# A change to a kernel

A Trainium2 kernel in raw Bass. Each change is traced through the code before it is run; then its result is given, and at the end why.

## The inputs

From the reference program:

~~~python
D_MODEL = 1024
BATCH = 1
SEQ = 1024
DEPTH = 1
F32 = jnp.float32
N_META = 16
EPS = 1e-5
ROPE_THETA = 500000.0
ATT_HEADS = 8
ATT_KV_HEADS = 2
ATT_HEAD_DIM = 64
ATT_WIDTH = ATT_HEADS * ATT_HEAD_DIM
IDX_HEADS = 8
IDX_DIM = 32
IDX_SCALE = (IDX_DIM ** -0.5) * (IDX_HEADS ** -0.5)
TOPK_MAX = 256
Q_BLOCK = 128
HG_HEADS = 4
HG_DK = 128
HG_DV = 128
HG_KWIDTH = HG_HEADS * HG_DK
HG_WIDTH = HG_HEADS * HG_DV
HG_CHUNK = 64
N_EXPERTS = 32
TOP_K = 4
D_FF = 1024
SWIGLU_LIMIT = 7.0
SWIGLU_ALPHA = 1.702
MOE_BLOCK = 128
IN_SPLITS = (ATT_WIDTH, ATT_KV_HEADS * ATT_HEAD_DIM, ATT_KV_HEADS * ATT_HEAD_DIM,
             IDX_HEADS * IDX_DIM, IDX_DIM, IDX_HEADS,
             HG_KWIDTH, HG_KWIDTH, HG_WIDTH, HG_WIDTH, D_MODEL, D_MODEL)
IN_COLS = sum(IN_SPLITS)
kernel_name = "hybrid_dsa_hgrn2_moe_meta"
_drawn_inputs = setup_inputs
def setup_inputs(seed: int = 0) -> dict:
    key = jax.random.key(seed)
    ks = jax.random.split(key, 20)
    D = D_MODEL
    def nrm(k, shape, scale):
        return jax.random.normal(k, shape, F32) * scale
    return {
        "x": nrm(ks[0], (BATCH, SEQ, D), 1.0),
        "meta_tokens": nrm(ks[1], (N_META, D), 1.0),
        "attn_norm_g": 1.0 + nrm(ks[2], (DEPTH, D), 0.01),
        "w_in": nrm(ks[3], (DEPTH, D, IN_COLS), D ** -0.5),
        "hgrn_norm_g": 1.0 + nrm(ks[4], (DEPTH, HG_WIDTH), 0.01),
        "w_up_attn": nrm(ks[5], (DEPTH, ATT_WIDTH, D), ATT_WIDTH ** -0.5),
        "w_up_hgrn": nrm(ks[6], (DEPTH, HG_WIDTH, D), HG_WIDTH ** -0.5),
        "w_out": nrm(ks[7], (DEPTH, D, D), D ** -0.5),
        "hgrn_lb_logits": nrm(ks[8], (DEPTH + 1, HG_KWIDTH), 0.5),
        "ffn_norm_g": 1.0 + nrm(ks[9], (DEPTH, D), 0.01),
        "router_w": nrm(ks[10], (DEPTH, D, N_EXPERTS), D ** -0.5),
        "router_b": nrm(ks[11], (DEPTH, N_EXPERTS), 0.01),
        "w_gate": nrm(ks[12], (DEPTH, N_EXPERTS, D, D_FF), D ** -0.5),
        "b_gate": nrm(ks[13], (DEPTH, N_EXPERTS, D_FF), 0.01),
        "w_up": nrm(ks[14], (DEPTH, N_EXPERTS, D, D_FF), D ** -0.5),
        "b_up": nrm(ks[15], (DEPTH, N_EXPERTS, D_FF), 0.01),
        "w_down": nrm(ks[16], (DEPTH, N_EXPERTS, D_FF, D), D_FF ** -0.5),
        "b_down": nrm(ks[17], (DEPTH, N_EXPERTS, D), 0.01),
        "final_norm_g": 1.0 + nrm(ks[18], (D,), 0.01),
    }
def setup_inputs(seed=0):
    import zlib
    import numpy as np
    out = dict(_drawn_inputs(seed))
    spreads = {}
    factors = {'hgrn_norm_g': 2.882, 'b_gate': 8.0, 'b_up': 8.0, 'b_down': 8.0, 'final_norm_g': 5.808}
    for name, (base, spread) in spreads.items():
        noise = np.random.default_rng([zlib.crc32(name.encode()), seed]).standard_normal(out[name].shape)
        drawn = base * np.exp(spread * noise) if base else spread * noise
        out[name] = __import__('jax').numpy.asarray(drawn.astype(out[name].dtype))
    for name, factor in factors.items():
        out[name] = (out[name] * factor).astype(out[name].dtype)
    return out
~~~

## The kernel

This version passes the check below. Parts that the changes do not touch are left out, as marked.

~~~python
from contextlib import ExitStack
import numpy as np
import concourse.bass as bass
from concourse import mybir
# ... lines 5 to 10 stand in the diff
P = 128
D = 1024
KT = D // P
# ... lines 14 to 16 left out
LP = NT * P
# ... lines 18 to 30 left out
HGW = HG_HEADS * HG_D
# ... lines 32 to 38 left out
ATT_SCALE = float(HD) ** -0.5
# ... lines 40 to 46 left out
N_EXP = 32
TOP = 4
HALF = 80
ITEM = 2 * HALF
MORE = TOP * L // ITEM
ITEMS = N_EXP + MORE
# ... lines 53 to 59 left out
def rope_tables():
    pos = np.arange(LP, dtype=np.float32)
    parts = []
    for rot, heads in ((ROT, QK_HEADS), (IROT, IDX_HEADS + 1)):
# ... lines 64 to 66 left out
        for f in (np.cos, np.sin):
            parts.append(np.tile(f(ang).astype(np.float32), (1, heads)))
    return np.concatenate(parts, axis=1)
class Chain:
    def __init__(self, eng, sem, base=0):
        self.eng, self.sem, self.base, self.n = eng, sem, base, 0
    def link(self, ins):
# ... lines 74 to 85 stand in the diff
        ms = sb("p_ms", [P, NT])
        rms = sb("p_rms", [P, NT])
        rstd = sb("p_rstd", [P, NT])
        xn = sb("p_xn", [P, 2, D])
        xnT = sb("p_xnT", [P, KT, LP])
        w = sb("p_w", [P, 2, KT, CW])
        NB = 6
        stage = sb("p_stage", [P, NB, CW])
        tp = ctx.enter_context(nc.psum_tensor("p_tp", [P, 2, 512], F32))
        acc = ctx.enter_context(nc.psum_tensor("p_acc", [P, NB, 512], F32))
# ... lines 96 to 103 left out
        s_xn = sem("p_xn_ready")
# ... lines 105 to 107 left out
        s_w = [sem(f"p_w_landed{b}") for b in range(2)]
# ... lines 109 to 114 left out
        block = ctx.enter_context(nc.Block())
        @block.sync
        def _(sp):
# ... lines 118 to 141 left out
        def _(pool):
            pool.dma_start(w[:, 0, :, :], w_in[:, :, 0:CW]).then_inc(s_w[0], 16)
            pool.dma_start(w[:, 1, :, :], w_in[:, :, CW:2 * CW]).then_inc(s_w[1], 16)
            with pool.Fori(1, CHUNKS // 2) as c2:
                for u in range(2):
                    pool.wait_ge(s_mm, (c2 - 1) * (2 * NT) + (u + 1) * NT)
                    pool.dma_start(w[:, u, :, :], w_in[:, :, bass.ds(c2 * (2 * CW) + u * CW, CW)]).then_inc(s_w[u], 16)
        @block.scalar
        def _(act):
# ... lines 151 to 172 left out
        def _(dve):
# ... lines 174 to 201 left out
        def _(pe):
# ... lines 203 to 214 left out
            with pe.Fori(0, CHUNKS // 2) as c2:
                for u in range(2):
                    pe.wait_ge(s_w[u], c2 * 16 + 16)
                    for t in range(NT):
# ... lines 219 to 226 left out
                        for k in range(KT):
# ... lines 228 to 241 stand in the diff
        t2 = sb("a_t2", [P, 4, (IDX_HEADS + 1) * IROT // 2])
# ... lines 243 to 276 left out
        s_dv = sem("a_dve_chain")
# ... lines 278 to 294 left out
        block = ctx.enter_context(nc.Block())
# ... lines 296 to 299 left out
        def _(sp):
# ... lines 301 to 320 left out
        def _(pool):
            pool.memset(start[:, :], 0.0).then_inc(s_mask, 1)
            pool.wait_ge(s_mask, 1)
            pool.affine_select(out=start[:, ZW:], in_=start[:, ZW:], compare_op=ALU.is_ge, fill=MASKED,
                               base=0, pattern=[[-1, P]], channel_multiplier=1).then_inc(s_mask, 1)
# ... lines 326 to 420 left out
            def take_rows(i):
                act.wait_ge(s_t, number["q", i] + 1)
                act.copy(qT[:, i % 2, :, :], ps_t[:, :].rearrange("p (m t) -> p m t", m=4)).then_inc(s_te, 1)
                act.wait_ge(s_t, number["k", i] + 1)
                act.copy(keyT[:, i * P:(i + 1) * P], ps_t[:, 0:P])
                act.copy(iqT[:, i % 2, :, :], ps_t[:, P:3 * P].rearrange("p (m t) -> p m t", m=2))
                act.copy(ikT[:, i * P:(i + 1) * P], ps_t[:, 3 * P:4 * P]).then_inc(s_te, 1)
# ... lines 428 to 463 left out
        def _(pe):
# ... lines 465 to 467 left out
            def turn_rows(i):
# ... lines 469 to 492 left out
            def logits(i, h):
# ... lines 494 to 539 left out
BL = 32
# ... lines 541 to 553 stand in the diff
        ones = sb("g_run", [P, HGW])
# ... lines 555 to 558 left out
        sg = sb("g_sg", [P, HGW])
# ... lines 560 to 588 left out
        s_dv = sem("g_dve_chain")
# ... lines 590 to 597 left out
        s_b = sem("g_b_ready")
# ... lines 599 to 602 left out
        s_a = sem("g_pairs_ready")
# ... lines 604 to 615 left out
        block = ctx.enter_context(nc.Block())
        @block.sync
        def _(sp):
            sp.dma_start(lb_rows[:, :], io["hgrn_lb_logits"].rearrange("r (h d) -> (r h) d", d=P)).then_inc(s_lb, 16)
            sp.dma_start(g_bc[:, :], io["hgrn_norm_g"].partition_broadcast(P)).then_inc(s_gb, 16)
            with sp.Fori(0, NT) as i:
                rows = bass.ds(i * P, P)
# ... lines 623 to 632 left out
        def _(pool):
            pool.memset(ones[:, :], 1.0).then_inc(s_cst, 1)
            pool.memset(cmask[:, :, :], 0.0).then_inc(s_cst, 1)
            pool.memset(state[:, 0, :], 0.0).then_inc(s_st0, 1)
            pool.wait_ge(s_cst, 2)
            pool.memset(blocks(ones[:, :])[:, :, 0:1], 0.0).then_inc(s_cst, 1)
            for j in range(NB4):
                pool.wait_ge(s_cst, 3 + j)
                pool.affine_select(out=cmask[BL * j:BL * (j + 1), :, :], in_=cmask[BL * j:BL * (j + 1), :, :],
                                   compare_op=ALU.is_gt, fill=1.0, base=0, pattern=[[0, HG_HEADS], [-1, BL]],
                                   channel_multiplier=1).then_inc(s_cst, 1)
# ... lines 644 to 720 left out
        def _(act):
# ... lines 722 to 751 left out
        def _(pe):
# ... lines 753 to 755 left out
            with pe.Fori(0, NT) as i:
# ... lines 757 to 785 left out
                for j in range(NB4):
                    r = slice(BL * j, BL * (j + 1))
                    pe.wait_ge(s_s, i * NB4 + j) if j else pe.wait_ge(s_st0, 1)
                    for h in range(HG_HEADS):
                        c = slice(h * P, (h + 1) * P)
                        pe.matmul(ps_o[r, c], qs[:, h * P + j * BL:h * P + (j + 1) * BL], state[:, j, c],
                                  start=True, stop=False)
# ... lines 793 to 805 stand in the diff
        wo = sb("m_wo", [P, KT, D])
        wr = sb("m_wr", [P, KT, N_EXP])
        rb = sb("m_rb", [P, N_EXP])
        g_bc = sb("m_g_bc", [P, D])
        br = sb("m_br", [P, 2, HGW])
        brT = sb("m_brT", [P, 2, KH, P])
        gate = sb("m_gate", [P, 2, D])
        eg = sb("m_eg", [P, 2, D])
        mixa = sb("m_mixa", [P, D])
        mix = sb("m_mix", [P, D])
        mixT = sb("m_mixT", [P, KT, P])
        hin = sb("m_hin", [P, D])
        h2 = sb("m_h2", [P, D])
# ... lines 819 to 824 stand in the diff
        ps_u = banks("m_ps_u", 4)
        ps_t = banks("m_ps_t", 1)
        ps_o = banks("m_ps_o", 2)
        s_w = sem("m_weights_landed")
# ... lines 829 to 831 left out
        s_bt = sem("m_branches_turned")
        s_bte = sem("m_branches_taken")
        s_u = sem("m_branch_products_ready")
        s_eg = sem("m_exp_gates_ready")
        s_dv = sem("m_dve_chain")
# ... lines 837 to 843 left out
        s_var = sem("m_variance_ready")
# ... lines 845 to 850 stand in the diff
        s_lg = sem("m_logits_ready")
# ... lines 852 to 865 left out
        def rows(i):
            return bass.ds(i * P, P)
        block = ctx.enter_context(nc.Block())
        @block.sync
        def _(sp):
            sp.dma_start(g_bc[:, :], io["ffn_norm_g"].partition_broadcast(P)).then_inc(s_w, 16)
            sp.dma_start(rb[:, :], io["router_b"].partition_broadcast(P)).then_inc(s_w, 16)
            sp.dma_start(wa[:, :, :], io["w_up_attn"][0].rearrange("(k p) n -> p k n", p=P)).then_inc(s_w, 16)
            sp.dma_start(wh[:, :, :], io["w_up_hgrn"][0].rearrange("(k p) n -> p k n", p=P)).then_inc(s_w, 16)
            sp.dma_start(wo[:, :, :], io["w_out"][0].rearrange("(k p) n -> p k n", p=P)).then_inc(s_w, 16)
            sp.dma_start(wr[:, :, :], io["router_w"][0].rearrange("(k p) n -> p k n", p=P)).then_inc(s_w, 16)
            def load(i):
                sp.wait_ge(s_bt, 2 * i)
                sp.dma_start(br[:, 0, :], scr["att"][rows(i), :]).then_inc(s_br, 16)
                sp.dma_start(br[:, 1, :], scr["hgr"][rows(i), :]).then_inc(s_br, 16)
                sp.wait_ge(s_eg, i)
                sp.dma_start(gate[:, :, :], scr["proj"][rows(i), C_GA:IN_COLS].rearrange("p (g c) -> p g c", g=2)
                             ).then_inc(s_gate, 16)
            def residual(i):
                sp.wait_ge(s_h2, i)
                sp.dma_start(hin[:, :], scr["h"][rows(i), :]).then_inc(s_h, 16)
# ... lines 887 to 894 stand in the diff
            sp.wait_ge(s_h2s, 16 * NT)
            sp.wait_ge(s_xns, 16 * NT)
            sp.wait_ge(s_lgs, 16 * NT)
        @block.tensor
        def _(pe):
            def branches(i):
                for j in range(2):
                    pe.wait_ge(s_br, 32 * i + 32)
                    pe.wait_ge(s_bte, 2 * i + j)
                    for k in range(KH):
                        last = pe.transpose(ps_b[:, 0, k * P:(k + 1) * P], br[:, j, k * P:(k + 1) * P], ident[:, :])
                    last.then_inc(s_bt, 1)
# ... lines 907 to 945 left out
        def _(act):
            def branches(i):
# ... lines 948 to 950 left out
                for j in range(2):
                    act.wait_ge(s_bt, 2 * i + (j + 1))
                    act.wait_ge(s_u, i)
                    act.copy(brT[:, j, :, :], ps_b[:, 0, :].rearrange("p (k t) -> p k t", t=P)).then_inc(s_bte, 1)
            def project(i):
# ... lines 956 to 962 left out
                act.activation(sq[:, :], h2[:, :], ACT.Square, accum_out=st[:, 0:1]).then_inc(s_ssq, 1)
                act.wait_ge(s_var, i + 1)
                act.activation(st[:, 2:3], st[:, 1:2], ACT.Ln).then_inc(s_ac, 1)
                act.wait_ge(s_ac, i + 1)
                act.activation(st[:, 3:4], st[:, 2:3], ACT.Exp, scale=-0.5).then_inc(s_rs, 1)
            def route(i):
                for n in range(2):
                    act.wait_ge(s_xt, 2 * i + (n + 1))
                    act.wait_ge(s_lg, i)
                    act.copy(xT[:, 4 * n:4 * n + 4, :],
                             ps_t[:, 0, :].rearrange("p (k t) -> p k t", t=P)).then_inc(s_xte, 1)
            skewed(act, (branches, project, route))
        @block.vector
        def _(dve):
# ... lines 977 to 988 left out
            def residual(i):
# ... lines 990 to 993 left out
                dve.tensor_tensor(h2[:, :], hin[:, :], ps_o[:, :, :].rearrange("p n c -> p (n c)"),
                                  ALU.add).then_inc(s_h2, 1)
# ... lines 996 to 1005 stand in the diff
                dve.tensor_tensor(lgt[:, 0, :], ps_t[:, 0, 0:N_EXP], rb[:, :], ALU.add).then_inc(s_lgb, 1)
# ... lines 1007 to 1017 stand in the diff
        topf = sb("r_topf", [P, NT, 8])
        gate = sb("r_gate", [P, NT, TOP])
        gsum = sb("r_gsum", [P, 2, NT])
# ... lines 1021 to 1027 stand in the diff
        ones = sb("r_ones", [P, P])
        pick = sb("r_pick", [P, TOP, NT, N_EXP])
# ... lines 1030 to 1044 left out
        s_dv = sem("r_dve_chain")
        s_sh = sem("r_gates_shifted")
        s_ge = sem("r_gates_exp")
        s_gate = sem("r_gates_ready")
        s_m = sem("r_chosen_ready")
# ... lines 1050 to 1054 left out
        block = ctx.enter_context(nc.Block())
        @block.sync
        def _(sp):
            sp.dma_start(lg[:, :, :], scr["logits"].rearrange("(t p) e -> p t e", p=P)).then_inc(s_lg, 16)
            sp.wait_ge(s_gate, 1)
            sp.dma_start(scr["gate"].rearrange("(t p) c -> p t c", p=P), gate[:, :, :]).then_inc(s_st, 16)
            sp.wait_ge(s_slot, 1)
            sp.dma_start(scr["slot"].rearrange("(t p) c -> p t c", p=P), slots_i[:, :, :]).then_inc(s_st, 16)
            sp.wait_ge(s_st, 32)
        @block.gpsimd
        def _(pool):
# ... lines 1066 to 1068 left out
            pool.dma_start(scr["token"][0:n * P, :].rearrange("(p n) o -> p (n o)", p=P), zero[:, 0:n]).then_inc(s_z, 16)
            ch.link(pool.iota(token[:, :], [[P, NT]], base=0, channel_multiplier=1))
# ... lines 1071 to 1077 stand in the diff
            ch.link(pool.memset(before[:, :], 1.0))
            pool.affine_select(out=before[:, :], in_=before[:, :], compare_op=ALU.is_gt, fill=0.0, base=0,
                               pattern=[[1, P]], channel_multiplier=-1)
# ... lines 1081 to 1092 left out
        def _(dve):
# ... lines 1094 to 1150 left out
            ch.link(dve.tensor_tensor(slots[:, :, :], slots[:, :, :], prod[:, :, 0:TOP], ALU.add))
            dve.tensor_copy(slots_i[:, :, :], slots[:, :, :]).then_inc(s_slot, 1)
            one = [1, MORE, N_EXP]
# ... lines 1154 to 1160 stand in the diff
        def _(act):
            act.wait_ge(s_sh, 1)
            act.activation(gate[:, :, :], gate[:, :, :], ACT.Exp).then_inc(s_ge, 1)
        @block.tensor
        def _(pe):
            pe.wait_ge(s_m, 1)
            w = NT * N_EXP
            pe.matmul(rank[:, 0:w], before[:, :], chosen[:, :, :].rearrange("p t e -> p (t e)"), start=True, stop=False)
            pe.matmul(rank[:, 0:w], ones[:, :], prior[:, 0:NT, :].rearrange("p t e -> p (t e)"), start=False, stop=True)
            pe.matmul(count[:, 0:N_EXP], ones[:, :], prior[:, NT, :], start=True, stop=True).then_inc(s_rank, 1)
POOL_SET = 4
# ... lines 1172 to 1199 stand in the diff
        s_be = sem("e_bias_ready")
        s_idx = sem("e_indices_landed")
        s_x = sem("e_rows_gathered")
# ... lines 1203 to 1239 stand in the diff
            def gather(i):
                pool.dma_start(idx[:, :].bitcast(I32),
                               scr["token"][bass.ds(i * ITEM, ITEM), :].rearrange("(a p) o -> p (a o)", a=2),
                               allow_slow_non_contiguous=True).then_inc(s_idx, 16)
                pool.wait_ge(s_idx, i * 16 + 16)
                pool.sem_inc(s_go, 1)
                for a_ in range(2):
# ... lines 1247 to 1253 stand in the diff
                gather(i + 1)
                pool.wait_ge(s_yte, i * 4 + 4)
                pool.dma_start(scr["y"][bass.ds(i * ITEM, ITEM), :].rearrange("(a p) d -> p a d", a=2),
# ... lines 1257 to 1308 stand in the diff
                    pe.wait_ge(s_xte, i * 4 + (4 + q + 1))
                    for k in range(4):
                        last = pe.transpose(tr[q][0:HALF, k * P:(k + 1) * P],
# ... lines 1312 to 1314 left out
        def _(dve):
# ... lines 1316 to 1348 stand in the diff
                    dve.wait_ge(s_yt, i * 4 + (q + 1))
                    dve.tensor_copy(yr[:, a_, half * 512:(half + 1) * 512], tr[q][0:HALF, :]).then_inc(s_yte, 1)
# ... lines 1351 to 1381 stand in the diff
        yg = sb("c_yg", [P, 2, TOP, D])
        hr = sb("c_hr", [P, 2, D])
        sq = sb("c_sq", [P, D])
# ... lines 1385 to 1397 left out
        block = ctx.enter_context(nc.Block())
        @block.sync
        def _(sp):
# ... lines 1401 to 1415 left out
        def _(pool):
            pool.wait_ge(s_in, 48)
            for t in range(OT):
                if t >= 2:
                    pool.wait_ge(s_sum, t - 1)
                for c in range(TOP):
                    pool.indirect_dma_start(out=yg[:, t % 2, c, :], out_offset=None, in_=scr["y"],
                                            in_offset=bass.IndirectOffsetOnAxis(ap=slot[:, t, c:c + 1], axis=0)
                                            ).then_inc(s_y[t % 2], 16)
        @block.vector
        def _(dve):
# ... lines 1427 to 1447 left out
        def _(act):
            for t in range(OT):
                b = t % 2
                act.wait_ge(s_sum, t + 1)
                if t:
                    act.wait_ge(s_sq, t)
                act.activation(sq[:, :], hr[:, b, :], ACT.Square, accum_out=st[:, b, 0:1]).then_inc(s_sq, 1)
                act.wait_ge(s_var, t + 1)
                act.activation(st[:, b, 2:3], st[:, b, 1:2], ACT.Ln).then_inc(s_ln, 1)
                act.wait_ge(s_ln, t + 1)
                act.activation(st[:, b, 3:4], st[:, b, 2:3], ACT.Exp, scale=-0.5).then_inc(s_rs, 1)
# ... lines 1459 to 1465 stand in the diff
            @block.gpsimd
            def _(pool):
                pool.memset(ident[:, :], 0.0).then_inc(s_c, 1)
# ... lines 1469 to 1484 stand in the diff
    io = {n: nc.dram_tensor(f"in_{n}", s, F32, kind="ExternalInput").ap() for n, s in shapes.items()}
    out = nc.dram_tensor("out_0", (1, SEQ, D), F32, kind="ExternalOutput").ap()
    scr = {n: nc.dram_tensor(f"scratch_{n}", s, dt, kind="Internal").ap() for n, (s, dt) in SCRATCH.items()}
# ... lines 1488 to 1502 left out
~~~

## The check

Each version is built for the chip and then run in the instruction-level simulator with its race detector on. The run must end, and the outputs must be finite and agree with the reference within bounds. A version can fail by a data race, a semaphore race, a deadlock, NaN or inf, wrong values, a read of memory that it has not written, or a refusal by the build. The simulator fills memory that was never written with NaN and refuses most reads of bytes that still belong to an earlier tile.

## Change 1, to the kernel above

~~~diff
--- before.py
+++ after.py
@@ -5,6 +5,7 @@
 F32 = mybir.dt.float32
 I32 = mybir.dt.int32
 U32 = mybir.dt.uint32
+F16 = mybir.dt.float16
 ALU = mybir.AluOpType
 ACT = mybir.ActivationFunctionType
 AX = mybir.AxisListType
@@ -74,12 +75,20 @@
         self.n += 1
         ins.then_inc(self.sem, 1)
         self.eng.wait_ge(self.sem, self.base + self.n)
+def clear(nc, sems):
+    with nc.Block() as block:
+        @block.gpsimd
+        def _(pool):
+            for s in sems:
+                pool.sem_clear(s)
 def stage_project(nc, io, scr, ident):
+    used = []
     with ExitStack() as ctx:
         def sb(name, shape, dt=F32):
             return ctx.enter_context(nc.sbuf_tensor(name, shape, dt))
         def sem(name):
-            return ctx.enter_context(nc.semaphore(name))
+            used.append(ctx.enter_context(nc.semaphore(name)))
+            return used[-1]
         h_rows = sb("p_h_rows", [P, NT, D])
         g_bc = sb("p_g_bc", [P, D])
         ssq = sb("p_ssq", [P, NT])
@@ -228,14 +237,17 @@
                             last = pe.matmul(acc[:, b, 0:CW], xnT[:, k, t * P:(t + 1) * P], w[:, u, k, :],
                                              start=(k == 0), stop=(k == KT - 1))
                         last.then_inc(s_mm, 1)
+    return used
 def stage_attention(nc, io, scr, ident):
     W = [min(P * (i + 1), L) for i in range(NT)]
     ZW = P * (NT - 1)
+    used = []
     with ExitStack() as ctx:
         def sb(name, shape, dt=F32):
             return ctx.enter_context(nc.sbuf_tensor(name, shape, dt))
         def sem(name):
-            return ctx.enter_context(nc.semaphore(name))
+            used.append(ctx.enter_context(nc.semaphore(name)))
+            return used[-1]
         tab = sb("a_tab", [P, NT, TAB])
         rows = sb("a_rows", [P, 2, C_HQ])
         t1 = sb("a_t1", [P, 4, QK_HEADS * ROT // 2])
@@ -541,13 +553,15 @@
 NB4 = P // BL
 BIG = 1.0e37
 def stage_hgrn(nc, io, scr, ident):
+    used = []
     with ExitStack() as ctx:
         def sb(name, shape, dt=F32):
             return ctx.enter_context(nc.sbuf_tensor(name, shape, dt))
         def bank(name):
             return ctx.enter_context(nc.psum_tensor(name, [P, 512], F32))
         def sem(name):
-            return ctx.enter_context(nc.semaphore(name))
+            used.append(ctx.enter_context(nc.semaphore(name)))
+            return used[-1]
         lb_rows = sb("g_lb_rows", [2 * HG_HEADS, P])
         lbt = sb("g_lbt", [P, 8, HG_HEADS])
         g_bc = sb("g_g_bc", [P, HGW])
@@ -793,13 +807,15 @@
                         last = pe.matmul(ps_o[r, c], at[r, h, :], v[r, c], start=False, stop=True)
                     last.then_inc(s_o, 1)
 def stage_merge(nc, io, scr, ident):
+    used = []
     with ExitStack() as ctx:
         def sb(name, shape, dt=F32):
             return ctx.enter_context(nc.sbuf_tensor(name, shape, dt))
         def banks(name, n):
             return ctx.enter_context(nc.psum_tensor(name, [P, n, 512], F32))
         def sem(name):
-            return ctx.enter_context(nc.semaphore(name))
+            used.append(ctx.enter_context(nc.semaphore(name)))
+            return used[-1]
         KH = HGW // P
         wa = sb("m_wa", [P, KH, D])
         wh = sb("m_wh", [P, KH, D])
@@ -819,6 +835,7 @@
         sq = sb("m_sq", [P, D])
         st = sb("m_st", [P, 4])
         xn = sb("m_xn", [P, D])
+        xs = sb("m_xs", [P, 2, D], F16)
         xT = sb("m_xT", [P, KT, P])
         lgt = sb("m_lgt", [P, 2, N_EXP])
         ps_b = banks("m_ps_b", 1)
@@ -845,6 +862,8 @@
         s_ac = sem("m_act_chain")
         s_rs = sem("m_rstd_ready")
         s_xn = sem("m_xn_ready")
+        s_xh = sem("m_xn_hi_ready")
+        s_xs = sem("m_xn_parts_ready")
         s_xns = sem("m_xn_stored")
         s_xt = sem("m_xn_turned")
         s_xte = sem("m_xn_taken")
@@ -887,8 +906,8 @@
                 sp.wait_ge(s_h2, i + 1)
                 sp.dma_start(scr["h2"][rows(i), :], h2[:, :]).then_inc(s_h2s, 16)
             def store(i):
-                sp.wait_ge(s_xn, i + 1)
-                sp.dma_start(scr["xn"][rows(i), :], xn[:, :]).then_inc(s_xns, 16)
+                sp.wait_ge(s_xs, i + 1)
+                sp.dma_start(scr["xn"][rows(i), :], xs[:, :, :].rearrange("p c d -> p (c d)")).then_inc(s_xns, 16)
                 sp.wait_ge(s_lgb, i + 1)
                 sp.dma_start(scr["logits"][rows(i), :], lgt[:, 0, :]).then_inc(s_lgs, 16)
             skewed(sp, (load, residual, store))
@@ -996,10 +1015,14 @@
                 dve.wait_ge(s_ssq, i + 1)
                 dve.tensor_scalar(st[:, 1:2], st[:, 0:1], 1.0 / D, EPS, ALU.mult, ALU.add).then_inc(s_var, 1)
                 dve.wait_ge(s_rs, i + 1)
-                dve.wait_ge(s_xns, 16 * i)
                 dve.wait_ge(s_xt, 2 * i)
                 dve.scalar_tensor_tensor(out=xn[:, :], in0=h2[:, :], scalar=st[:, 3:4], in1=g_bc[:, :],
                                          op0=ALU.mult, op1=ALU.mult).then_inc(s_xn, 1)
+                dve.wait_ge(s_xns, 16 * i)
+                dve.wait_ge(s_xn, i + 1)
+                dve.tensor_copy(xs[:, 0, :], xn[:, :]).then_inc(s_xh, 1)
+                dve.wait_ge(s_xh, i + 1)
+                dve.tensor_tensor(xs[:, 1, :], xn[:, :], xs[:, 0, :], ALU.subtract).then_inc(s_xs, 1)
             def bias(i):
                 dve.wait_ge(s_lg, i + 1)
                 dve.wait_ge(s_lgs, 16 * i)
@@ -1007,11 +1030,13 @@
             dve.wait_ge(s_w, 16 * 6)
             skewed(dve, (merge, residual, bias))
 def stage_route(nc, io, scr, items, n_items):
+    used = []
     with ExitStack() as ctx:
         def sb(name, shape, dt=F32):
             return ctx.enter_context(nc.sbuf_tensor(name, shape, dt))
         def sem(name):
-            return ctx.enter_context(nc.semaphore(name))
+            used.append(ctx.enter_context(nc.semaphore(name)))
+            return used[-1]
         lg = sb("r_lg", [P, NT, N_EXP])
         top = sb("r_top", [P, NT, 8])
         topi = sb("r_topi", [P, NT, 8], U32)
@@ -1021,7 +1046,7 @@
         expert = sb("r_expert", [P, N_EXP])
         first = sb("r_first", [P, N_EXP])
         work = sb("r_work", [P, MORE])
-        item_id = sb("r_item_id", [1, ITEMS])
+        item_id = sb("r_item_id", [1, ITEMS + 1])
         valid = sb("r_valid", [P, NT])
         pad = sb("r_pad", [P, TOP])
         before = sb("r_before", [P, P])
@@ -1071,7 +1096,7 @@
             pool.iota(expert[:, :], [[1, N_EXP]], base=0, channel_multiplier=0, allow_small_or_imprecise_dtypes=True)
             pool.iota(first[:, :], [[ITEM, N_EXP]], base=0, channel_multiplier=0, allow_small_or_imprecise_dtypes=True)
             pool.iota(work[:, :], [[1, MORE]], base=0, channel_multiplier=0, allow_small_or_imprecise_dtypes=True)
-            pool.iota(item_id[:, :], [[1, ITEMS]], base=0, channel_multiplier=0, allow_small_or_imprecise_dtypes=True)
+            pool.iota(item_id[:, :], [[1, ITEMS + 1]], base=0, channel_multiplier=0, allow_small_or_imprecise_dtypes=True)
             pool.iota(pad[:, :], [[P, TOP]], base=PAD, channel_multiplier=1, allow_small_or_imprecise_dtypes=True)
             pool.memset(ones[:, :], 1.0)
             pool.memset(valid[:, :], 1.0)
@@ -1154,7 +1179,7 @@
             ch.link(dve.tensor_tensor(cmp[:, :, :], more[0:1, 2, :].unsqueeze(1).to_broadcast(one),
                                       work[0:1, :].unsqueeze(2).to_broadcast(one), ALU.is_le))
             ch.link(dve.tensor_reduce(item_id[:, N_EXP:ITEMS], cmp[:, :, :], AX.X, ALU.add))
-            ch.link(dve.tensor_scalar(item_id[:, N_EXP:ITEMS], item_id[:, N_EXP:ITEMS], float(N_EXP - 1), None, ALU.min))
+            ch.link(dve.tensor_scalar(item_id[:, N_EXP:], item_id[:, N_EXP:], float(N_EXP - 1), None, ALU.min))
             ch.link(dve.tensor_copy(items[:, :], item_id[:, :]))
             ch.link(dve.tensor_scalar(n_items[:, :], more[0:1, 2, N_EXP - 1:N_EXP], float(N_EXP), None, ALU.add))
         @block.scalar
@@ -1172,28 +1197,39 @@
 D_FF = 1024
 FT = D_FF // P
 LIMIT, ALPHA = 7.0, 1.702
-def stage_experts(nc, io, scr, ident, items, n_items):
+WS = 256.0
+QK = 2
+QN = KT // QK
+RING = QN
+MATS = ("gate", "up", "down")
+PARTS = ((0, 0), (0, 1), (1, 0))
+def stage_experts(nc, io, scr, ident, ident16, items, n_items):
+    used = []
     with ExitStack() as ctx:
         def sb(name, shape, dt=F32):
             return ctx.enter_context(nc.sbuf_tensor(name, shape, dt))
         def sem(name):
-            return ctx.enter_context(nc.semaphore(name))
-        w = {m: sb(f"e_w_{m}", [P, KT, D_FF]) for m in ("gate", "up", "down")}
+            used.append(ctx.enter_context(nc.semaphore(name)))
+            return used[-1]
+        raw = sb("e_raw", [P, RING, QK, D_FF])
+        w = {m: sb(f"e_w_{m}", [P, 2, KT, D_FF], F16) for m in MATS}
         bT = sb("e_bT", [P, 3, FT, N_EXP])
         be = sb("e_be", [P, 3, FT])
         idx = sb("e_idx", [HALF, 2], U32)
-        xg = sb("e_xg", [HALF, 2, D])
-        xT = sb("e_xT", [P, KT, ITEM])
+        xg = sb("e_xg", [HALF, 2, 2 * D], F16)
+        xT = sb("e_xT", [P, KT, 2, ITEM], F16)
         g = sb("e_g", [P, FT, ITEM])
         sg = sb("e_sg", [P, FT, ITEM])
-        u = sb("e_u", [P, 2, ITEM])
-        a = sb("e_a", [P, FT, ITEM])
+        u = sb("e_u", [P, FT, ITEM])
+        a = sb("e_a", [P, FT, 2, ITEM], F16)
         yT = sb("e_yT", [P, KT, ITEM])
         yr = sb("e_yr", [HALF, 2, D])
         ACC, TR = 4, 4
         acc = [ctx.enter_context(nc.psum_tensor(f"e_acc{b}", [P, 512], F32)) for b in range(ACC)]
         tr = [ctx.enter_context(nc.psum_tensor(f"e_tr{b}", [P, 512], F32)) for b in range(TR)]
-        s_w = {m: sem(f"e_{m}_landed") for m in w}
+        s_raw = [sem(f"e_raw_landed{b}") for b in range(RING)]
+        s_hi = {m: sem(f"e_{m}_hi_ready") for m in MATS}
+        s_lo = {m: sem(f"e_{m}_lo_ready") for m in MATS}
         s_b = sem("e_biases_landed")
         s_bt = sem("e_biases_turned")
         s_bte = sem("e_biases_taken")
@@ -1203,37 +1239,58 @@
         s_go = sem("e_gathers_started")
         s_xt = sem("e_rows_turned")
         s_xte = sem("e_rows_taken")
-        s_gm = sem("e_gate_products")
+        s_m = {m: sem(f"e_{m}_products") for m in MATS}
         s_ge = sem("e_gate_taken")
-        s_um = sem("e_up_products")
         s_ue = sem("e_up_taken")
-        s_dm = sem("e_down_products")
         s_de = sem("e_down_taken")
         s_sg = sem("e_sigmoid_ready")
         s_gs = sem("e_gated_ready")
         s_dv = sem("e_dve_chain")
+        s_ag = sem("e_act_whole")
+        s_ah = sem("e_act_hi_ready")
         s_a = sem("e_act_ready")
         s_yt = sem("e_y_turned")
         s_yte = sem("e_y_taken")
         s_y = sem("e_y_stored")
         block = ctx.enter_context(nc.Block())
-        bias_rows = xg[0:N_EXP, :, :]
+        bias_rows = [g[0:N_EXP, :, :].rearrange("p f t -> p (f t)")[:, 0:D], sg[0:N_EXP, :, :].rearrange("p f t -> p (f t)")[:, 0:D],
+                     u[0:N_EXP, :, :].rearrange("p f t -> p (f t)")[:, 0:D]]
         def count_of(eng):
             return eng.value_load(n_items[0:1, 0:1], min_val=N_EXP, max_val=ITEMS)
         def expert_of(eng, i):
             return eng.value_load(items[0:1, bass.ds(i, 1)], min_val=0, max_val=N_EXP - 1)
+        def split_hi(act, m, item, turn, q):
+            act.wait_ge(s_raw[q], turn * 16 + 16)
+            act.wait_ge(s_m[m], item * FT)
+            act.activation(w[m][:, 0, QK * q:QK * (q + 1), :], raw[:, q, :, :], ACT.Copy, scale=WS
+                           ).then_inc(s_hi[m], 1)
+        def split_lo(dve, m, item, q):
+            dve.wait_ge(s_hi[m], item * QN + (q + 1))
+            dve.scalar_tensor_tensor(out=w[m][:, 1, QK * q:QK * (q + 1), :].rearrange("p k f -> p (k f)"),
+                                     in0=raw[:, q, :, :].rearrange("p k f -> p (k f)"), scalar=WS,
+                                     in1=w[m][:, 0, QK * q:QK * (q + 1), :].rearrange("p k f -> p (k f)"),
+                                     op0=ALU.mult, op1=ALU.subtract).then_inc(s_lo[m], 1)
         @block.sync
         def _(sp):
-            sp.dma_start(bias_rows[:, 0, :], io["b_gate"][0]).then_inc(s_b, 16)
-            sp.dma_start(bias_rows[:, 1, :], io["b_up"][0]).then_inc(s_b, 16)
-            sp.dma_start(yr[0:N_EXP, 0, :], io["b_down"][0]).then_inc(s_b, 16)
+            for j, m in enumerate(MATS):
+                sp.dma_start(bias_rows[j], io[f"b_{m}"][0]).then_inc(s_b, 16)
             n = count_of(sp)
+            def load(m, e, q):
+                src = io[f"w_{m}"][0][bass.ds(e, 1), QK * P * q:QK * P * (q + 1), :].rearrange("o (k p) f -> p (o k) f", p=P)
+                sp.dma_start(raw[:, q, :, :], src).then_inc(s_raw[q], 16)
+            e = expert_of(sp, 0)
+            for q in range(QN):
+                load("gate", e, q)
+            for q in range(QN):
+                sp.wait_ge(s_lo["gate"], q + 1)
+                load("up", e, q)
             with sp.Fori(0, n) as i:
                 e = expert_of(sp, i)
-                for m, used in (("gate", s_gm), ("up", s_um), ("down", s_dm)):
-                    sp.wait_ge(used, i * FT)
-                    src = io[f"w_{m}"][0][bass.ds(e, 1), :, :].rearrange("o (k p) f -> p (o k) f", p=P)
-                    sp.dma_start(w[m][:, :, :], src).then_inc(s_w[m], 16)
+                e_next = expert_of(sp, i + 1)
+                for m, ee, last, k in (("down", e, "up", 1), ("gate", e_next, "down", 1), ("up", e_next, "gate", 2)):
+                    for q in range(QN):
+                        sp.wait_ge(s_lo[last], (i + (k - 1)) * QN + (q + 1))
+                        load(m, ee, q)
         @block.gpsimd
         def _(pool):
             n = count_of(pool)
@@ -1247,7 +1304,6 @@
                     pool.indirect_dma_start(out=xg[:, a_, :], out_offset=None, in_=scr["xn"],
                                             in_offset=bass.IndirectOffsetOnAxis(ap=idx[:, a_:a_ + 1], axis=0)
                                             ).then_inc(s_x, 16)
-            pool.wait_ge(s_bt, 3)
             gather(0)
             with pool.Fori(0, n) as i:
                 pool.wait_ge(s_xt, i * 4 + 4)
@@ -1257,52 +1313,55 @@
                                yr[:, :, :]).then_inc(s_y, 16)
             pool.wait_ge(s_y, n * 16)
             pool.wait_ge(s_x, n * 32 + 32)
+            pool.wait_ge(s_lo["gate"], n * QN + QN)
+            pool.wait_ge(s_lo["up"], n * QN + QN)
         @block.tensor
         def _(pe):
             n = count_of(pe)
             pe.wait_ge(s_b, 48)
-            for j, src in enumerate((bias_rows[:, 0, :], bias_rows[:, 1, :], yr[0:N_EXP, 0, :])):
+            for j in range(3):
                 for f in range(FT):
-                    last = pe.transpose(tr[j][:, f * N_EXP:(f + 1) * N_EXP], src[:, f * P:(f + 1) * P],
+                    last = pe.transpose(tr[j][:, f * N_EXP:(f + 1) * N_EXP], bias_rows[j][:, f * P:(f + 1) * P],
                                         ident[0:N_EXP, 0:N_EXP])
                 last.then_inc(s_bt, 1)
             pe.wait_ge(s_bte, 3)
-            def turn(i):
+            def turn_rows(i):
                 pe.wait_ge(s_x, i * 32 + 32)
                 for q in range(4):
+                    t16 = tr[q][:, :].bitcast(F16)
                     for k in range(2):
-                        for a_ in range(2):
-                            c = k * ITEM + a_ * HALF
-                            last = pe.transpose(tr[q][:, c:c + HALF], xg[:, a_, (2 * q + k) * P:(2 * q + k + 1) * P],
-                                                ident[0:HALF, 0:HALF])
+                        for part in range(2):
+                            for a_ in range(2):
+                                c = (k * 2 + part) * ITEM + a_ * HALF
+                                r = part * D + (2 * q + k) * P
+                                last = pe.transpose(t16[:, c:c + HALF], xg[:, a_, r:r + P], ident16[0:HALF, 0:HALF])
                     last.then_inc(s_xt, 1)
-            turn(0)
+            def product(m, f, x):
+                for k in range(KT):
+                    for j, (wp, xp) in enumerate(PARTS):
+                        last = pe.matmul(acc[f % ACC][:, 0:ITEM], w[m][:, wp, k, f * P:(f + 1) * P], x[:, k, xp, :],
+                                         start=(k == 0 and j == 0), stop=(k == KT - 1 and j == len(PARTS) - 1))
+                last.then_inc(s_m[m], 1)
+            turn_rows(0)
             with pe.Fori(0, n) as i:
                 pe.wait_ge(s_xte, i * 4 + 4)
-                pe.wait_ge(s_w["gate"], i * 16 + 16)
+                pe.wait_ge(s_lo["gate"], i * QN + QN)
+                pe.wait_ge(s_de, i * FT)
                 for f in range(FT):
-                    pe.wait_ge(s_ge, i * FT + (f + 1 - ACC)) if f >= ACC else pe.wait_ge(s_de, i * FT)
-                    for k in range(KT):
-                        last = pe.matmul(acc[f % ACC][:, 0:ITEM], w["gate"][:, k, f * P:(f + 1) * P], xT[:, k, :],
-                                         start=(k == 0), stop=(k == KT - 1))
-                    last.then_inc(s_gm, 1)
-                pe.wait_ge(s_w["up"], i * 16 + 16)
+                    if f >= ACC:
+                        pe.wait_ge(s_ge, i * FT + (f + 1 - ACC))
+                    product("gate", f, xT)
+                pe.wait_ge(s_lo["up"], i * QN + QN)
                 for f in range(FT):
                     pe.wait_ge(s_ge, i * FT + (f + 1 + FT - ACC)) if f < ACC else pe.wait_ge(s_ue, i * FT + (f + 1 - ACC))
-                    for k in range(KT):
-                        last = pe.matmul(acc[f % ACC][:, 0:ITEM], w["up"][:, k, f * P:(f + 1) * P], xT[:, k, :],
-                                         start=(k == 0), stop=(k == KT - 1))
-                    last.then_inc(s_um, 1)
+                    product("up", f, xT)
                 pe.wait_ge(s_yte, i * 4)
-                turn(i + 1)
-                pe.wait_ge(s_w["down"], i * 16 + 16)
-                pe.wait_ge(s_a, i * FT + FT)
+                turn_rows(i + 1)
+                pe.wait_ge(s_lo["down"], i * QN + QN)
+                pe.wait_ge(s_a, i * (FT // 2) + FT // 2)
                 for f in range(KT):
                     pe.wait_ge(s_ue, i * FT + (f + 1 + FT - ACC)) if f < ACC else pe.wait_ge(s_de, i * FT + (f + 1 - ACC))
-                    for k in range(FT):
-                        last = pe.matmul(acc[f % ACC][:, 0:ITEM], w["down"][:, k, f * P:(f + 1) * P], a[:, k, :],
-                                         start=(k == 0), stop=(k == FT - 1))
-                    last.then_inc(s_dm, 1)
+                    product("down", f, a)
                 for q in range(4):
                     a_, half = q // 2, q % 2
                     pe.wait_ge(s_de, i * FT + (4 * half + 4) if a_ == 0 else i * FT + FT)
@@ -1316,33 +1375,39 @@
             n = count_of(dve)
             for j in range(3):
                 dve.wait_ge(s_bt, j + 1)
-                dve.tensor_copy(bT[:, j, :, :], tr[j][:, 0:FT * N_EXP].rearrange("p (f e) -> p f e", e=N_EXP)
-                                ).then_inc(s_bte, 1)
+                dve.tensor_scalar(bT[:, j, :, :], tr[j][:, 0:FT * N_EXP].rearrange("p (f e) -> p f e", e=N_EXP),
+                                  WS if j == 0 else 1.0, None, ALU.mult).then_inc(s_bte, 1)
             dve.wait_ge(s_bte, 3)
+            for m in ("gate", "up"):
+                for q in range(QN):
+                    split_lo(dve, m, 0, q)
             with dve.Fori(0, n) as i:
                 e = expert_of(dve, i)
                 dve.wait_ge(s_de, i * FT)
                 dve.tensor_copy(be[:, :, :], bT[:, :, :, bass.ds(e, 1)].rearrange("p j f o -> p j (f o)")).then_inc(s_be, 1)
                 dve.wait_ge(s_be, i + 1)
-                dve.wait_ge(s_a, i * FT)
                 for f in range(FT):
-                    dve.wait_ge(s_gm, i * FT + (f + 1))
-                    dve.tensor_scalar(g[:, f, :], acc[f % ACC][:, 0:ITEM], be[:, 0, f:f + 1], LIMIT,
+                    dve.wait_ge(s_m["gate"], i * FT + (f + 1))
+                    dve.tensor_scalar(g[:, f, :], acc[f % ACC][:, 0:ITEM], be[:, 0, f:f + 1], LIMIT * WS,
                                       ALU.add, ALU.min).then_inc(s_ge, 1)
-                dve.wait_ge(s_ge, i * FT + FT)
+                    if f % 2 == 1:
+                        split_lo(dve, "down", i, f // 2)
                 dve.wait_ge(s_sg, i + 1)
                 dve.tensor_tensor(g[:, :, :], g[:, :, :], sg[:, :, :], ALU.mult).then_inc(s_gs, 1)
                 dve.wait_ge(s_gs, i + 1)
-                for f in range(FT):
-                    ch = Chain(dve, s_dv, base=i * FT + f)
-                    dve.wait_ge(s_um, i * FT + (f + 1))
-                    dve.tensor_scalar(u[:, 0, :], acc[f % ACC][:, 0:ITEM], be[:, 1, f:f + 1], LIMIT,
-                                      ALU.add, ALU.min).then_inc(s_ue, 1)
-                    dve.wait_ge(s_ue, i * FT + (f + 1))
-                    ch.link(dve.tensor_scalar(u[:, 1, :], u[:, 0, :], -LIMIT, 1.0, ALU.max, ALU.add))
-                    if f == 0:
-                        dve.wait_ge(s_dm, i * FT)
-                    dve.tensor_tensor(a[:, f, :], u[:, 1, :], g[:, f, :], ALU.mult).then_inc(s_a, 1)
+                for h in range(FT // 2):
+                    ch = Chain(dve, s_dv, base=i * (FT // 2) + h)
+                    pair = slice(2 * h, 2 * h + 2)
+                    dve.wait_ge(s_ue, i * FT + (2 * h + 2))
+                    ch.link(dve.tensor_scalar(u[:, pair, :], u[:, pair, :], LIMIT, -LIMIT, ALU.min, ALU.max))
+                    dve.scalar_tensor_tensor(out=g[:, pair, :], in0=u[:, pair, :], scalar=1.0, in1=g[:, pair, :],
+                                             op0=ALU.add, op1=ALU.mult).then_inc(s_ag, 1)
+                    split_lo(dve, "gate", i + 1, h)
+                    dve.wait_ge(s_ah, i * (FT // 2) + (h + 1))
+                    dve.scalar_tensor_tensor(out=a[:, pair, 1, :], in0=g[:, pair, :], scalar=1.0 / WS,
+                                             in1=a[:, pair, 0, :], op0=ALU.mult, op1=ALU.subtract).then_inc(s_a, 1)
+                for q in range(QN):
+                    split_lo(dve, "up", i + 1, q)
                 dve.wait_ge(s_y, i * 16)
                 for q in range(4):
                     a_, half = q // 2, q % 2
@@ -1351,31 +1416,54 @@
         @block.scalar
         def _(act):
             n = count_of(act)
-            def take_rows(i):
+            def take_rows(i, q):
+                act.wait_ge(s_xt, i * 4 + (q + 1))
+                act.copy(xT[:, 2 * q:2 * q + 2, :, :], tr[q][:, :].bitcast(F16)[:, 0:4 * ITEM]
+                         .rearrange("p (k c t) -> p k c t", k=2, c=2)).then_inc(s_xte, 1)
+            for q in range(QN):
+                split_hi(act, "gate", 0, 0, q)
+            for q in range(QN):
+                split_hi(act, "up", 0, 1, q)
+            for q in range(4):
+                take_rows(0, q)
+            with act.Fori(0, n) as i:
+                for q in range(QN):
+                    split_hi(act, "down", i, i * 3 + 2, q)
+                act.wait_ge(s_ge, i * FT + FT)
+                act.activation(sg[:, :, :], g[:, :, :], ACT.Sigmoid, scale=ALPHA / WS).then_inc(s_sg, 1)
+                act.wait_ge(s_be, i + 1)
+                def whole(h):
+                    act.wait_ge(s_ag, i * (FT // 2) + (h + 1))
+                    act.activation(a[:, 2 * h:2 * h + 2, 0, :], g[:, 2 * h:2 * h + 2, :], ACT.Copy,
+                                   scale=1.0 / WS).then_inc(s_ah, 1)
+                act.wait_ge(s_m["down"], i * FT)
+                for f in range(FT):
+                    act.wait_ge(s_m["up"], i * FT + (f + 1))
+                    act.activation(u[:, f, :], acc[f % ACC][:, 0:ITEM], ACT.Identity, bias=be[:, 1, f:f + 1],
+                                   scale=1.0 / WS).then_inc(s_ue, 1)
+                    if f % 2 == 1:
+                        if f >= 3:
+                            whole(f // 2 - 1)
+                        split_hi(act, "gate", i + 1, i * 3 + 3, f // 2)
+                whole(FT // 2 - 1)
                 for q in range(4):
-                    act.wait_ge(s_xt, i * 4 + (q + 1))
-                    if not isinstance(i, int):
-                        act.wait_ge(s_um, i * FT)
-                    act.copy(xT[:, 2 * q:2 * q + 2, :], tr[q][:, 0:2 * ITEM].rearrange("p (k t) -> p k t", k=2)
-                             ).then_inc(s_xte, 1)
-            take_rows(0)
-            with act.Fori(0, n) as i:
-                act.wait_ge(s_ge, i * FT + FT)
-                act.wait_ge(s_gs, i)
-                act.activation(sg[:, :, :], g[:, :, :], ACT.Sigmoid, scale=ALPHA).then_inc(s_sg, 1)
-                take_rows(i + 1)
+                    take_rows(i + 1, q)
                 for f in range(KT):
-                    act.wait_ge(s_dm, i * FT + (f + 1))
+                    act.wait_ge(s_m["down"], i * FT + (f + 1))
                     act.wait_ge(s_yt, i * 4)
                     act.activation(yT[:, f, :], acc[f % ACC][:, 0:ITEM], ACT.Identity,
-                                   bias=be[:, 2, f:f + 1]).then_inc(s_de, 1)
+                                   bias=be[:, 2, f:f + 1], scale=1.0 / WS).then_inc(s_de, 1)
+                    if f % 2 == 1:
+                        split_hi(act, "up", i + 1, i * 3 + 4, f // 2)
 def stage_combine(nc, io, out, scr):
     OT = SEQ // P
+    used = []
     with ExitStack() as ctx:
         def sb(name, shape, dt=F32):
             return ctx.enter_context(nc.sbuf_tensor(name, shape, dt))
         def sem(name):
-            return ctx.enter_context(nc.semaphore(name))
+            used.append(ctx.enter_context(nc.semaphore(name)))
+            return used[-1]
         g_bc = sb("c_g_bc", [P, D])
         slot = sb("c_slot", [P, OT, TOP], U32)
         gate = sb("c_gate", [P, OT, TOP])
@@ -1459,7 +1547,8 @@
 def hybrid_layer(nc, io, out, scr):
     with ExitStack() as ctx:
         ident = ctx.enter_context(nc.sbuf_tensor("ident", [P, P], F32))
-        items = ctx.enter_context(nc.sbuf_tensor("items", [1, ITEMS], I32))
+        ident16 = ctx.enter_context(nc.sbuf_tensor("ident16", [P, P], F16))
+        items = ctx.enter_context(nc.sbuf_tensor("items", [1, ITEMS + 1], I32))
         n_items = ctx.enter_context(nc.sbuf_tensor("n_items", [1, 1], I32))
         s_c = ctx.enter_context(nc.semaphore("constants"))
         with nc.Block() as block:
@@ -1469,16 +1558,18 @@
                 pool.wait_ge(s_c, 1)
                 pool.affine_select(out=ident[:, :], in_=ident[:, :], compare_op=ALU.not_equal, fill=1.0,
                                    base=0, pattern=[[-1, P]], channel_multiplier=1).then_inc(s_c, 1)
-        stage_project(nc, io, scr, ident)
+                pool.wait_ge(s_c, 2)
+                pool.tensor_copy(ident16[:, :], ident[:, :]).then_inc(s_c, 1)
+        clear(nc, stage_project(nc, io, scr, ident))
         stage_attention(nc, io, scr, ident)
         stage_hgrn(nc, io, scr, ident)
         stage_merge(nc, io, scr, ident)
         stage_route(nc, io, scr, items, n_items)
-        stage_experts(nc, io, scr, ident, items, n_items)
+        stage_experts(nc, io, scr, ident, ident16, items, n_items)
         stage_combine(nc, io, out, scr)
 SCRATCH = {
     "h": ((LP, D), F32), "proj": ((LP, IN_COLS), F32), "att": ((LP, ATT_HEADS * HD), F32), "hgr": ((LP, HGW), F32),
-    "h2": ((LP, D), F32), "xn": ((LP, D), F32), "logits": ((LP, N_EXP), F32), "gate": ((LP, TOP), F32),
+    "h2": ((LP, D), F32), "xn": ((LP, 2 * D), F16), "logits": ((LP, N_EXP), F32), "gate": ((LP, TOP), F32),
     "slot": ((LP, TOP), U32), "token": ((TABLE, 1), I32), "y": ((SLOTS, D), F32),
 }
 def build(nc, shapes):
~~~

### Trace

1. Hunks in order.
- `F16` is named. `clear` adds a block in which Pool clears a list of semaphores. Every `sem` helper now appends to `used`; only `stage_project` and its caller use the list for clearing.
- Merge: `xs` [P,2,D] F16, semaphores `s_xh` and `s_xs`; the store reads `xs`, and the `s_xns` wait moves behind the write of `xn`.
- Route: `item_id` and `items` gain one column.
- Experts: a ring `raw` of 4 slots, F16 `w`, `xg`, `xT`, `a`; `u` grows to FT rows; bias rows move to `g`, `sg`, `u`; new `s_raw`, `s_hi`, `s_lo`, `s_m`, `s_ag`, `s_ah`; the wait on `s_bt` leaves Pool.
- Top: `ident16`, the call to `clear`, and `scr["xn"]` becomes (LP, 2D) F16.

2. Does the clear cross a pending wait or increment? The clears sit in their own block after the project block. The passing stages hand scratch DRAM from block to block with no semaphore of their own, so a block ends only when its engines meet. Weight loads of project are consumed by `pe.wait_ge(s_w[u], c2 * 16 + 16)`. The end of the SP part is left out. How semaphore numbers are reused, and what a block uses for its own meeting, are not printed. Some uncertainty remains here.

3. `ident16`: Pool copies from `ident` after `pool.wait_ge(s_c, 2)`, which covers the GpSimd core-to-core hazard that the Trainium skill's GPSIMD Engine Reference warns of. Its readers are in later blocks.

4. Merge, item i. `xn` is written, `s_xn` reaches i+1, then `dve.wait_ge(s_xn, i + 1)`, then the copy to `xs[:,0]`, the wait on `s_xh`, and the subtraction. Both read-after-write pairs have waits. `xs` is overwritten only after `s_xns` 16*i, so for i=1 store 0 has landed. Does the next `xn` write catch the old reader? Between them DVE waits for `s_ssq` i+2, which ACT raises from the newer `h2`, itself written by DVE behind the subtraction in a strict FIFO. PE's reading is covered by `s_xt` 2*i. The store has 2048 F16 elements per row on both sides.

5. Route: ITEMS = 32 + 26 = 58. Column 58 holds iota value 58; `item_id[:, N_EXP:]` includes it in the min with 31. `expert_of(sp, i + 1)` for i=57 reads column 58, which is written and in range.

6. Space in experts, in bytes: `raw` 32768, `w` 3*32768, `bT` 3072, `xg` 8192, six of 5120, `yr` 8192, small parts: about 181400. That lies well under 208 KiB.

7. Bias rows: 32 partitions by 1280 values, sliced to 1024. PE waits 48, the full sum. `g` is next written by DVE after `s_bt` 3; `sg` by ACT after `s_ge` 8; `u` by ACT after `s_m["up"]` 1. All follow the transposes. `xg` is no longer shared, so Pool's removed wait had nothing left to protect.

8. Ring. Slot q turns: gate0 = 0, up0 = 1, down(i) = 3i+2, gate(i+1) = 3i+3, up(i+1) = 3i+4. ACT waits `turn * 16 + 16` with the same numbers. SP reload conditions for i=0, q=0: down waits `s_lo["up"]` 1, gate waits `s_lo["down"]` 1, up waits `s_lo["gate"]` 5, that is (0+1)*4+1. For i=57, up waits 58*4+q+1, which DVE's item 58 split raises. `s_lo` implies `s_hi`, so both readers of `raw` have ended. Only one DMA per slot semaphore is ever in flight.

9. `w` overwriting: `act.wait_ge(s_m[m], item * FT)` demands all products of item-1; DVE's half follows `s_hi`. PE reads after `s_lo` i*4+4.

10. Transposes of rows: largest column is 3*160+80+80 = 640 F16, 1280 bytes, inside one bank. Output dtype equals input dtype; runs of 80 start at even columns, so the PSUM page's pairing rule is satisfied. `take_rows` reads [k, part, t] as written. `xT` is replaced after ACT has waited for `s_m["up"]` i*8+8. Y transposes wait `s_xte` i*4+4+q+1; new row transposes wait `s_yte` i*4.

11. Is a cycle possible between ACT and DVE? Item 0: ACT splits down 0..3 high; its raw needs `s_lo["up"]`, done by DVE before the loop. DVE takes gate f=0,1, splits down 0, and so on to f=7. ACT makes the sigmoid. ACT up f=0,1, then gate(1) high 0. DVE h=0 waits `s_ue` 2, raises `s_ag` 1, splits gate low 0, then waits `s_ah` 1. ACT f=2,3 then `whole(0)`: `s_ag` is 1 already. ACT f=5 needs `s_ag` 2, for which DVE needs `s_ue` 4: present. `whole(3)` closes the phase. PE up f=4 needs `s_ue` 1, present. DVE then waits for up(1) high; ACT makes these at down f=1,3,5,7. PE's down needs `s_a` 4, already raised, and `s_x` 64, which Pool issues after `s_xt` 4. Nothing circular appears; a middle item repeats it with offsets, and item 57 ends with prefetches of item 58 that Pool waits out.

12. Reuse of activations. `u` of item i+1 follows `whole(3)` of i, which saw `s_ag`. `sg` lost its `s_gs` wait, yet `s_ag` follows DVE's own wait on `s_gs`. DVE lost the wait on full `s_ge`, but `s_sg` follows ACT's `s_ge` wait. `a` high is written after `s_m["down"]` i*8 and low after `s_ah`. `be` is rewritten after `s_de` i*8.

13. Banks: up f<4 waits `s_ge` f+5, down f<4 waits `s_ue` f+5, which now comes from ACT, the reader of that bank; the next gate waits `s_de` in full. No two engines meet in a bank.

14. Values. Gate: acc is 256 times the product, bias times 256, limit 7*256, sigmoid scale 1.702/256. Up and down scale by 1/256 with unscaled bias. The pair op gives 256*(u+1)*g*sigmoid, and `whole` divides by 256. Scaled weights are around 8, far inside F16. Three of four part products leave only the low-by-low term out. The router still uses F32 `xn`. Accumulation starts only at k=0, j=0.

15. Operands: mixed F32/F16 inputs in SBUF start at partition 0 and DVE computes in FP32; PE takes F16 against F16; F16 writes by ACT and DVE go to SBUF only.

16. No fault followed from the printed lines. The riskiest new access is the reload of `raw[:, q]`, closed by `sp.wait_ge(s_lo[last], ...)`. The residual risk is `clear` on already released semaphores and unseen builder rules. The forecast is a pass.

Verdict before the run: it passes the check (chance of passing: 77 in 100).

### Result

The version passed the check.

## Why change 1 passed

A near version deadlocked:

~~~text
DeadlockException: Deadlock detected!
simulate(): machine quiescent with 6 timeline(s) still parked — deadlock:
  Core 0: DVE waits for an instruction of its own.
  The program has branches, so an instruction said to be still to come may never run.
  Core 0: DVE is stuck at I-5761 (TensorScalarPtr, kernel.py:1008): m_xn_parts_ready (Sem198) is 0 and must be >= 1. DVE I-5764 (TensorTensor, kernel.py:1013) would add 1, but comes 2 instructions after this wait, on the same engine; 2 more instructions would add to it.
[cut]
~~~

From that version to this one (the hunks that bear on the fault; 11 others are left out):

~~~diff
--- before.py
+++ after.py
@@ -971,7 +986,4 @@
                 act.activation(st[:, 3:4], st[:, 2:3], ACT.Exp, scale=-0.5).then_inc(s_rs, 1)
             def route(i):
-                act.wait_ge(s_xn, i + 1)
-                act.wait_ge(s_xns, 16 * i)
-                act.copy(xs[:, 0, :], xn[:, :]).then_inc(s_xh, 1)
                 for n in range(2):
                     act.wait_ge(s_xt, 2 * i + (n + 1))
@@ -1005,11 +1017,12 @@
                 dve.wait_ge(s_rs, i + 1)
                 dve.wait_ge(s_xt, 2 * i)
-                dve.wait_ge(s_xs, i)
                 dve.scalar_tensor_tensor(out=xn[:, :], in0=h2[:, :], scalar=st[:, 3:4], in1=g_bc[:, :],
                                          op0=ALU.mult, op1=ALU.mult).then_inc(s_xn, 1)
-            def bias(i):
+                dve.wait_ge(s_xns, 16 * i)
                 dve.wait_ge(s_xn, i + 1)
+                dve.tensor_copy(xs[:, 0, :], xn[:, :]).then_inc(s_xh, 1)
                 dve.wait_ge(s_xh, i + 1)
                 dve.tensor_tensor(xs[:, 1, :], xn[:, :], xs[:, 0, :], ALU.subtract).then_inc(s_xs, 1)
+            def bias(i):
                 dve.wait_ge(s_lg, i + 1)
                 dve.wait_ge(s_lgs, 16 * i)
~~~

The place most easily broken is the DVE order in merge. The message shows `skewed` issuing item 1's `residual` before item 0's `bias`.

The near version kept the subtraction that raises `s_xs` in `bias`, while `residual` began its `xn` write with `dve.wait_ge(s_xs, i)`. At i=1 that needs 1. DVE was parked there on `m_xn_parts_ready`, which was 0, with the raising TensorTensor I-5764 2 instructions later on the same engine. An in-order queue cannot reach it.

This version drops that wait and runs `tensor_copy` into `xs[:, 0, :]` and the subtraction into `xs[:, 1, :]` inside `residual`, directly after the `xn` write. The reuse of `xn` needs no `s_xs` wait: its new non-PE readers are DVE instructions issued ahead of the next item's `h2` write, and before it rewrites `xn` DVE waits for `s_ssq`, which ACT raises from that `h2` (step 4). `dve.wait_ge(s_xn, i + 1)` and `dve.wait_ge(s_xh, i + 1)` cover the read-after-write pairs, which the VectorE page says need a semaphore.

The cross-engine wait that the repair adds on DVE, `dve.wait_ge(s_xns, 16 * i)`, closes too. It stands after `s_h2` is raised. SP issues the previous `xs` store on `s_xs` alone, before it waits for `s_lgb`, so the store does not need the `bias` still queued on DVE.

The rule comes from the code and the message.

The trace in hindsight. The forecast was right. Step 4 carries the merge check: it pairs `s_xn`, `s_xh` and `s_xns` with their accesses. It is incomplete, though: it never set `residual(i)` against `bias(i-1)` under `skewed`, nor asked whether the `s_xns` wait could park DVE ahead of what SP's store needs. Step 11 looked for a cycle in the experts only, and its counts hold (`s_ue` 2 and 4, `s_ag` 2, `s_a` 4).

Step 2 rested on left-out SP lines and on an inferred meeting of engines at a block's end. The pass settles in the simulator that `clear` and the builder rules left open in step 16 raise no fault; the chip was not run.

To carry over. When work in a skewed pipeline moves between stages or gains a wait, write out one engine's real stage order and check that each wait's increment is not queued behind it on the same engine.
